# A change to a kernel

A Trainium2 kernel in Tile. Each change is traced through the code before it is run; then its result is given, and at the end why.

## The inputs

From the reference program:

~~~python
D_MODEL = 1024
BATCH = 1
SEQ = 1024
DEPTH = 1
DEC_BATCH = 8
DEC_SEQ = 16
PAST_LEN = 1024
CHUNK = 64
Q_BLOCK = 128
M_EXPAND = 2
D_INNER = M_EXPAND * D_MODEL
M_HEADDIM = 64
M_HEADS = D_INNER // M_HEADDIM
M_GROUPS = 8
M_HPG = M_HEADS // M_GROUPS
D_STATE = 128
CONV_K = 4
CONV_DIM = D_INNER + 2 * M_GROUPS * D_STATE
SSD_CHUNK = CHUNK
A_HEADS = 16
A_HEADDIM = 64
D_ATTN = A_HEADS * A_HEADDIM
IN_SIZES = (D_INNER, CONV_DIM, M_HEADS, D_ATTN, D_ATTN, D_ATTN, A_HEADS, D_ATTN, D_MODEL, D_MODEL)
D_IN = D_INNER + CONV_DIM + M_HEADS + 4 * D_ATTN + A_HEADS + 2 * D_MODEL
DN_ALPHA = (2 * DEPTH) ** 0.25
DN_BETA = (8 * DEPTH) ** -0.25
LN_EPS = 1e-5
RMS_EPS = 1e-5
kernel_name = 'hybrid_ssd_fox_stream_step'
~~~

The reference program's inputs, by name, type and shape:

~~~text
x_prompt: float32 [1, 1024, 1024]
x_sample: float32 [8, 16, 1024]
cache_k: float32 [1, 8, 1024, 16, 64]
cache_v: float32 [1, 8, 1024, 16, 64]
cache_logf: float32 [1, 8, 1024, 16]
state_ssm: float32 [1, 8, 32, 64, 128]
state_conv: float32 [1, 8, 3, 4096]
w_in: float32 [1, 1024, 12336]
conv_w: float32 [1, 4, 4096]
conv_b: float32 [1, 4096]
dt_bias: float32 [1, 32]
a_log: float32 [1, 32]
d_skip: float32 [1, 32]
mnorm_w: float32 [1, 2048]
b_f: float32 [1, 16]
b_merge: float32 [1, 2048]
w_br_m: float32 [1, 2048, 1024]
w_br_a: float32 [1, 1024, 1024]
w_out: float32 [1, 1024, 1024]
ln_g: float32 [1, 1024]
ln_b: float32 [1, 1024]
~~~

## The kernel

This version passes the check below. Parts that the changes do not touch are left out, as marked.

~~~python
from contextlib import ExitStack
import numpy as np
import concourse.bacc as bacc
import concourse.bass as bass
import concourse.tile as tile
from concourse import mybir
from concourse._compat import with_exitstack
from concourse.bass_utils import run_bass_kernel_spmd
F32 = mybir.dt.float32
F32R = mybir.dt.float32r
BF16 = mybir.dt.bfloat16
AF = mybir.ActivationFunctionType
# ... lines 13 to 15 left out
P = 128
# ... lines 17 to 38 left out
        at = {"z0": Z0 + 256 * g, "z1": Z0 + 256 * g + 128, "x0": XS0 + 256 * g, "x1": XS0 + 256 * g + 128,
              "b": B0 + 128 * g, "c": C0 + 128 * g}
# ... lines 41 to 67 left out
        at = 0
# ... lines 69 to 113 left out
def trunk_step(ctx: ExitStack, tc: tile.TileContext, I, O):
    nc = tc.nc
    ve, ac, po, te, sy = nc.vector, nc.scalar, nc.gpsimd, nc.tensor, nc.sync
    dr = ctx.enter_context(tc.tile_pool(name="dr", bufs=1, space=DRAM))
# ... lines 118 to 125 left out
        return pt_pool.get(tag, ps).tile([P, 512], F32, tag=tag, name=name, bufs=lazy.get("bufs", {}).get(tag, 2))
# ... lines 127 to 143 left out
    t_d = dr.tile([32, P, 1024], F32, name="t_d")
# ... lines 145 to 152 left out
    todo = [(I["wt"][i], scale, 1024) for i, (_, scale) in enumerate(in_tiles())]
# ... lines 154 to 165 left out
    def split(more=True):
# ... lines 167 to 171 left out
        with tc.high_priority(6000):
            if scale is None:
                ac.copy(hi[:, :cols], raw[:, :cols])
                lazy.get("sub", po).tensor_tensor(lo[:, :cols], raw[:, :cols], hi[:, :cols].bitcast(F32), ALU.subtract)
            else:
                ac.mul(hi[:, :cols], raw[:, :cols], scale)
                ve.scalar_tensor_tensor(lo[:, :cols], raw[:, :cols], scale, hi[:, :cols].bitcast(F32),
                                        ALU.mult, ALU.subtract)
# ... lines 180 to 223 left out
        at, w = CONST_COLS[n]
# ... lines 225 to 243 left out
    SUMS = ("T1", "T2", "T4", "T3")
    def weights_of(p, which):
        return I["wbr"][4 + 2 * p + which + 4 * (p // 4)]
    def sum_of(r, p, name):
        out, x, y = {"T1": ("B11", "B12", "B11"), "T2": ("B11", "B22", "B11"), "T4": ("B21", "B21", "B11"),
                     "T3": ("B12", "B22", "B12")}[name]
        ve.tensor_tensor(r[p, out], r[p, x], r[p, y], ALU.subtract)
        return r[p, out]
    def sums_in_values():
        r, made = {}, {}
        def load_raw(p):
            for n in ("B11", "B12", "B22", "B21"):
                t = r[p, n] = vp.tile([P, 512], F32, tag="wvr", name=f"ws{n}_{p}", bufs=4)[:]
                i = 512 * int(n[1]) - 512
                sy.dma_start(t, weights_of(p, int(n[2]) - 1)[:, i:i + 512])
        load_raw(0)
        yield
        for at in range(14):
            if at >= 2:
                for i, t in enumerate(made[at - 2][1:]):
                    sy.dma_start(t_d[at - 2][:, 512 * i:512 * i + 512], t.bitcast(F32))
            if 1 <= at <= 12:
                x, h, l = made[at - 1]
                ac.copy(h, x)
                po.tensor_tensor(l, x, h.bitcast(F32), ALU.subtract)
                if at % 4 == 0 and at < 12:
                    load_raw(at // 4)
            if at < 12:
                h, l = (vp.tile([P, 2 * CW], F32R, tag="xr", name=f"wt{at}{x}", bufs=3)[:, 0:512] for x in "hl")
                made[at] = (sum_of(r, at // 4, SUMS[at % 4]), h, l)
            yield
    def CP(n):
        at, w = CONST_COLS[n]
        return cpro[:, at:at + w]
    def load_x(c, k, n):
# ... lines 279 to 282 left out
        ve.tensor_tensor(X[c][1][:, ks, :], xr[:, 0:n], X[c][0][:, ks, :].bitcast(F32), ALU.subtract)
    def load_wv(k, n):
# ... lines 285 to 288 left out
        ve.tensor_tensor(wv[k][1][:, ns], raw[:], wv[k][0][:, ns].bitcast(F32), ALU.subtract)
# ... lines 290 to 292 left out
        te.matmul(d, xh, wh, start=(k == 0), stop=False)
        te.matmul(d, xh, wl, start=False, stop=False)
        te.matmul(d, xl, wh, start=False, stop=(k == KT - 1))
# ... lines 296 to 304 left out
    with tc.manual_schedule():
# ... lines 306 to 328 left out
        ve.tensor_tensor(wd[:, :, 1, :], raw, wd[:, :, 0, :].bitcast(F32), ALU.subtract)
# ... lines 330 to 378 left out
        for _ in sums:
# ... lines 380 to 383 left out
    def tables():
# ... lines 385 to 395 left out
        yield 1
# ... lines 397 to 406 left out
        for n in (13, 11, 9, 7, 5, 3, 1):
            ve.tensor_tensor(pl[:], pl[:], s2[:], ALU.mult)
            ve.tensor_scalar(pl[:], pl[:], 1.0 / n, None, ALU.add)
        ve.tensor_tensor(pl[:], pl[:], s[:], ALU.mult)
        ve.tensor_scalar(uf, uf, 0.0, None, ALU.max)
        ve.scalar_tensor_tensor(uf, pl[:], 2.0, uf, ALU.mult, ALU.add)
        uv = u[:]
        ve.tensor_copy(dtm[:], uv[:, :, 0:32])
        ve.scalar_tensor_tensor(catm[:, :, 0:32], dtm[:], -1.0,
                                alog[:, None, :].to_broadcast([P, 9, 32]), ALU.mult, ALU.mult)
        ve.tensor_scalar(catm[:, :, 32:48], uv[:, :, 32:48], -1.0, None, ALU.mult)
        sy.dma_start(O["logf"], catm[:, :, 32:48])
        yield 8
        ve.memset(sfx[:, SEQ:SEQ + 1], 0.0)
        for q in range(1, -1, -1):
            d = pt("u", f"sfx{q}")
            for j in range(4):
                te.matmul(d[:, j * P:(j + 1) * P], clf[:, 4 * q + j, :], CP("trige"), start=True, stop=True)
            for j in range(3, -1, -1):
                b = 4 * q + j
                ve.tensor_scalar(sfx[:, b * P:(b + 1) * P], d[:, j * P:(j + 1) * P],
                                 sfx[:, (b + 1) * P:(b + 1) * P + 1], None, ALU.add)
            yield 4
        po.tensor_scalar(nsf[:], sfx[:, 1:SEQ + 1], -1.0, None, ALU.mult)
        sy.dma_start(cs_d[:, 0:SEQ], nsf[:])
        yield 20
        cf = catm[:].rearrange("p b c -> p (b c)")
        q1 = pt("y", "q1")
        te.matmul(q1[:, :384], C("tri"), cf[:, :384], start=True, stop=True)
        te.matmul(q1[:, 384:432], C("bd"), cf[:, 384:432], start=True, stop=True)
        q1v = q1[:, :432].rearrange("p (b c) -> p b c", c=48)
        ve.tensor_scalar(nacum[:], q1v[:, :, 0:32], -1.0, None, ALU.mult)
        ve.tensor_copy(ckt[:], q1v[:, 0:8, 32:48])
        ac.activation(xac[:], q1v[:, 8, 0:32], AF.Exp)
        yield 2
        q2 = pt("y", "q2")
        te.matmul(q2[:, :384], CP("trigt"), cf[:, :384], start=True, stop=True)
        te.matmul(q2[:, 384:432], CP("bdgt"), cf[:, 384:432], start=True, stop=True)
        q2v = q2[:, :432].rearrange("p (b c) -> p b c", c=48)
        ac.activation(wdt[:], q2v[:, :, 0:32], AF.Exp)
        ma = pp.tile([P, 8, 32], F32, name="ma")
        ve.tensor_tensor(ma[:], catm[:, 8:9, 0:32].to_broadcast([P, 8, 32]),
                         C("smask")[:, :, None].to_broadcast([P, 8, 32]), ALU.mult)
        yield 2
        q3 = pt("y", "q3")
        te.matmul(q3[:, :384], fones[:], cf[:, :384], start=True, stop=True)
        q3v = q3[:, :384].rearrange("p (b c) -> p b c", c=48)
        ve.memset(pre[:, 0, :], 0.0)
        for b in range(1, 8):
            ve.tensor_tensor(pre[:, b, :], pre[:, b - 1, :], q3v[:, b - 1, 32:48], ALU.add)
        ve.tensor_tensor(ckt[:], ckt[:], pre[:], ALU.add)
        ac.activation(ea[:], q3v[:, :, 0:32], AF.Exp)
        yield 2
        q4 = pt("y", "q4")
        te.matmul(q4[:, :256], fones[:], ma[:].rearrange("p b h -> p (b h)"), start=True, stop=True)
        ac.activation(eas[:], q4[:, :256].rearrange("p (b h) -> p b h", h=32), AF.Exp)
        yield 2
        for c in range(NCH):
            d = pt("t", f"fm{c}")
            for j in range(3):
                b = 3 * c + j
                te.matmul(d[:48, j * P:(j + 1) * P], catm[:, b, :], C("tri") if b < 8 else C("bd"),
                          start=True, stop=True)
            ac.copy(acf[:, ch(c)], d[0:32, :CW])
            sy.dma_start(ac_d[:, ch(c)], acf[:, ch(c)])
            if c == 2:
                ve.tensor_copy(ff[:], d[32:48, 256:384])
            yield 3
        csv = cs_d[:].rearrange("(hp b e) k -> hp b e k", b=8, e=2)
        for b in range(8):
            sy.dma_start(csv[:, b, :, SEQ:], ff[:])
    def sums_aside(pool):
        r, made = {}, []
        def load_raw(p):
            for j, names in enumerate((("B11", "B21"), ("B12", "B22"))):
                t = pool.tile([P, 1024], F32, tag=f"ws{j}", name=f"ws{p}_{j}", bufs=2)
                sy.dma_start(t[:], weights_of(p, j))
                r[p, names[0]], r[p, names[1]] = t[:, 0:512], t[:, 512:1024]
        def parts(p, i, x):
            o = pool.tile([P, 1024], F32R, tag="wt", name=f"wt{p}_{i}", bufs=3)
# ... lines 487 to 496 stand in the diff
                t = s[name] = pool.tile([P, 512], F32, tag="wq", name=f"wq{p}_{i}", bufs=6)[:]
                ve.tensor_copy(t[:, 0:1], lazy["token"])
                ve.tensor_tensor(t, r[p, x], s[y] if y in s else r[p, y], ALU.subtract)
                if made:
                    parts(*made.pop(0))
# ... lines 502 to 509 stand in the diff
            lazy["token"] = t[:, 0:1]
            next(lazy["aside"], None)
    def conv_dense(ct, name, sconv, nconv):
        out, raws_ = [], []
        def evac(c, d):
            raw = spa.tile([P, PAD + 256 + 8 * SW], F32, tag="raw", name=f"raw{name}_{c}", bufs=5)
            acc = spa.tile([P, CW], F32, tag="acc", name=f"acc{name}_{c}", bufs=16)
            n = CW if c < 2 else 256
            w3, bias = cw[:, ct, 3:4], cb[:, ct:ct + 1]
            if c == 0:
                po.memset(raw[:, 0:PAD], 0.0)
            else:
                po.tensor_copy(raw[:, 0:PAD], raws_[-1][:, CW:CW + PAD])
            ac.copy(raw[:, PAD:PAD + n], d[:, :n])
            ac.activation(acc[:], d, AF.Identity, bias=bias, scale=w3)
            parts = [(acc[:, :n], lambda j: raw[:, j:j + n])]
            if c == 2:
                sv = raw[:, PAD + 256:].rearrange("p (b w) -> p b w", w=SW)
                po.tensor_copy(sv[:, :, 0:3], sconv.rearrange("p (b w) -> p b w", w=3))
                ac.copy(sv[:, :, 3:], d[:, 256:].rearrange("p (b w) -> p b w", w=16))
                parts.append((acc[:, 256:].rearrange("p (b w) -> p b w", w=16), lambda j: sv[:, :, j:j + 16]))
                po.tensor_copy(nconv[:, 0:3], raw[:, 256:259])
                po.tensor_copy(nconv[:, 3:].rearrange("p (b w) -> p b w", w=3), sv[:, :, 16:])
            for a, src in parts:
                for j in range(3):
                    ve.scalar_tensor_tensor(a, src(j), cw[:, ct, j:j + 1], a, ALU.mult, ALU.add)
            ac.activation(raw[:, :CW], acc[:], AF.Tanh)
            ve.scalar_tensor_tensor(acc[:], raw[:, :CW], 1.0, acc[:], ALU.add, ALU.mult)
            raws_.append(raw)
            aside(acc)
            out.append(acc)
        dense(X, evac)
        return out
    def silu_dense(pool, tag, name, bufs, whole=None):
        out = []
        def evac(c, d):
            if whole is None:
                z = pool.tile([P, CW], F32, tag=tag, name=f"{name}_{c}", bufs=bufs)[:]
            else:
                z = whole[:, ch(c)]
            ac.activation(z, d, AF.Tanh)
            ve.scalar_tensor_tensor(z, z, 1.0, d, ALU.add, ALU.mult)
            out.append(z)
            aside(z)
        dense(X, evac)
        return out
    def group_dense(g):
        sconv = spa.tile([P, 4, 24], F32, tag="sconv", name=f"sconv{g}", bufs=2)
        nconv = spa.tile([P, 4, 27], F32, tag="nconv", name=f"nconv{g}", bufs=2)
        sy.dma_start(sconv[:], I["state_conv"][g])
        ct = dict(x0=(2 * g, 0), x1=(2 * g + 1, 1), b=(16 + g, 2), c=(24 + g, 3))
        r = {}
        for n in GROUP_ORDER:
            if n[0] == "z":
                r[n] = silu_dense(spa, "z", f"z{g}{n}", 9)
            else:
                i, at = ct[n]
                r[n] = conv_dense(i, f"{g}{n}", sconv[:, at, :], nconv[:, at, :])
        sy.dma_start(O["conv"][g], nconv[:])
        return r
    squares = {}
    def square_sums(g, tag):
        sqs = squares.pop(g)
        pss = pt(tag, f"ss{g}")
        for c in range(NCH):
            te.matmul(pss[32 * c:32 * c + 32, :CW], ones[:], sqs[:, c, :], start=True, stop=True)
        return pss
    def square_rows(g, pss):
        srow = lazy["spb"].tile([P, CW], F32, tag="yt", name=f"srow{g}", bufs=2)
        ac.copy(srow[:96, :], pss[:96, :CW])
        for c in range(NCH):
            sy.dma_start(ss_d[g:g + 1, ch(c)], srow[32 * c:32 * c + 1, :])
    def group(g, r):
        sp = lazy["spb"]
        xs, z, Bf, Cf = [r["x0"], r["x1"]], [r["z0"], r["z1"]], r["b"], r["c"]
        s0 = sp.tile([P, 8, 256], F32, tag="s0", name=f"s0_{g}", bufs=1)
        sy.dma_start(s0[:], I["state_ssm"][g])
        hs = slice(4 * g, 4 * g + 4)
        Y = 2.25
        st = {"S": None}
        xdt, wx, bt, Sb, mm, ces, yps, cbms = {}, {}, {}, {}, {}, {}, {}, {}
        sq = {}
        def transp(b):
# ... lines 593 to 610 left out
            ve.tensor_tensor(bl, tp[:, 256:384], bh.bitcast(F32), ALU.subtract)
            ac.copy(wh, wv)
            po.tensor_tensor(wl, wv, wh.bitcast(F32), ALU.subtract)
            sy.dma_start(up_d[g], parts[:].bitcast(F32))
        def stack():
            stk = sp.tile([112, 4, 384], F32R, tag="stk", name=f"stk{g}", bufs=1)
            src = up_d[g].rearrange("(q i t) c -> i t q c", q=4, i=2)
            for i in range(2):
                for r, (b0, w0) in enumerate(((0, 256), (0, 512), (128, 256))):
# ... lines 620 to 635 left out
        def states(c):
            blks = range(3 * c, min(3 * c + 3, 8))
            dS = []
            for j, b in enumerate(blks):
# ... lines 640 to 750 left out
        def sample_state(ups):
            sv = s0[:].rearrange("p (h q i) c -> p h i q c", h=2, i=2)
            for (h, i), up in ups.items():
                part = sv[:, h, i]
                ve.tensor_tensor(part, part, up[:].rearrange("p (q c) -> p q c", q=2), ALU.add)
                yield Y / 4
        rows(0, 0)
        rows(0, 1)
        for c in range(NCH):
            for j in range(3):
                transp(3 * c + j)
                yield Y
                if c and j == 0:
# ... lines 764 to 766 left out
                    yield 2 * Y
            cbt(c)
            yield Y
            if c == 2:
                st["stk"] = stack()
                yield Y
            decay(c, 0)
            yield Y
            states(c)
            yield Y
# ... lines 777 to 783 left out
            yield Y
        yield Y + 1
        ups = readout(2)
        yield 2 * Y
        yield from sample_state(ups)
# ... lines 789 to 793 left out
    def gate_dense(j, pool, tag, bufs, queue=sy):
# ... lines 795 to 802 left out
    def q_and_gate(hp):
# ... lines 804 to 809 left out
        def evac_q(c, d):
            a, b = halves(c)
            ac.copy(qh[:, b], d[:, a])
            ve.tensor_tensor(ql[:, b], d[:, a], qh[:, b].bitcast(F32), ALU.subtract)
# ... lines 814 to 821 left out
    def keys(hp, r):
# ... lines 823 to 826 left out
        def evac_k(c, d):
# ... lines 828 to 834 left out
            ve.tensor_tensor(kl[:, b], d[:, a], kh[:, b].bitcast(F32), ALU.subtract)
# ... lines 836 to 839 left out
    def load(what, hp, half, i):
        if hp < 8:
            t = lazy["fp"].tile([P, 4, 512], F32, tag="kv", name=f"{what}c{hp}_{half}_{i}", bufs=3)
            ac.dma_start(t[:], I["cache_" + what][hp, half, i])
            kvs.append(t)
    def pair(hp, r):
# ... lines 846 to 860 left out
        def scores(j, i):
# ... lines 862 to 867 left out
            for x in range(2):
# ... lines 869 to 871 left out
                for at, (kk, qq) in enumerate(((kh, qh), (kh, ql), (kl, qh))):
# ... lines 873 to 910 left out
        def share(unit, js):
# ... lines 912 to 917 left out
            for i, j in enumerate(js):
                mb[j] = t[:, i]
        def less(j, part, parts):
# ... lines 921 to 923 left out
            ve.tensor_tensor(w, w, mb[j][:, :, None, :].to_broadcast([P, 2, k1 - k0, 256]), ALU.subtract)
# ... lines 925 to 928 left out
        def values(*js):
            o = pt("u", f"o{hp}_{js[0]}")
            for at, j in reversed(list(enumerate(js))):
# ... lines 932 to 966 left out
        def s_scores(half):
# ... lines 968 to 982 left out
            for at, (ks, src) in enumerate(((slice(0, SEQ), old[:].rearrange("p i k -> p (i k)")),
# ... lines 984 to 1028 left out
        before = lazy.pop("after", None)
# ... lines 1030 to 1033 left out
        plan = [
# ... lines 1035 to 1048 left out
            (25.5, 0.0, (last, 3), (load, "v", hp, 0, 1), (load_vt,)),
# ... lines 1050 to 1058 left out
            (37.2, 0.0, (weights, 2, 0, 3), (load, "k", hp, 1, 0)),
            (38.4, 0.0, (weights, 2, 1, 3)),
            (39.8, 0.0, (weights, 2, 2, 3), (load, "k", hp, 1, 1), (s_bias, 1)),
            (45.7, 4.4, (values, 2), (scores, 1, 0), (scores, 1, 1), (least, 1, 0)),
            (46.0, 0.0, (load, "v", hp, 1, 0)),
# ... lines 1064 to 1067 left out
            (58.9, 0.0, (load, "v", hp, 1, 1)),
# ... lines 1069 to 1073 left out
            (69.0, 0.0, (weights, 1, 0, 2), (load, "k", hp + 1, 0, 0)),
            (70.4, 0.0, (weights, 1, 1, 2)),
            (71.8, 0.0, (weights, 0, 0, 1)),
            (74.8, 7.4, (values, 0, 1), (sums, 1), (s_values, 1, 0), (s_values, 1, 1), (sums, 0), (s_norm, 1), (load, "k", hp + 1, 0, 1)),
            (81.0, 0.0, (load, "v", hp + 1, 0, 0)),
# ... lines 1079 to 1082 left out
        for i, (at, cost, *fns) in enumerate(plan):
            if i:
                yield (at - plan[i - 1][0]) / TICK
# ... lines 1086 to 1095 left out
    for _ in lazy.pop("aside"):
# ... lines 1097 to 1126 left out
    load("k", 0, 0, 0)
    load("k", 0, 0, 1)
    load("v", 0, 0, 0)
# ... lines 1130 to 1148 left out
    mp = m2.enter_context(tc.tile_pool(name="mp", bufs=1, reuse_waits="tile"))
# ... lines 1150 to 1153 left out
    def parted(slots, i, y):
        for c in range(NCH):
            h, l = slots[c][0][:, i, :], slots[c][1][:, i, :]
            ac.copy(h, y[:, ch(c)])
            ve.tensor_tensor(l, y[:, ch(c)], h.bitcast(F32), ALU.subtract)
    def load_rows(slots, delay, pace):
        ys = []
        for kt in range(4):
            ys.append(mp.tile([P, T], F32, tag="yr", name=f"yr0{kt}", bufs=4))
            sy.dma_start(ys[kt][:], ya_d[kt])
        yield delay
        for i in range(4):
            parted(slots, i, ys[i])
            yield pace
# ... lines 1168 to 1183 left out
    with tc.manual_schedule():
        flow.start(load_rows(A0, 5, 2))
        flow.step()
        after = lazy.pop("after")
        flow.after(2, after[0])
        flow.after(4, after[1])
        for j in range(GATES_SSD + 7 + GATES_FOX, 16):
            gate_dense(j, mp, "gt", 2)
        flow.drain()
    ps_stack.close()
    pt_pool.update(dict.fromkeys("tyu", ctx.enter_context(
        tc.tile_pool(name="psm", bufs=1, space=PSUM, reuse_waits="tile"))))
    lazy["bufs"] = {}
    banks += ["t", "y", "u"]
    sums_stack, raw_stack = ExitStack(), ExitStack()
    slot = {}
    ROWS = [range(4, 12), (0, 1, 2, 3, 12, 13, 14, 15)]
    def put(name, i, src):
        (h, l), at = slot[name]
        ac.copy(h[:, at + i, :], src)
        ve.tensor_tensor(l[:, at + i, :], src, h[:, at + i, :].bitcast(F32), ALU.subtract)
    c0, c1, c2 = (ch(c) for c in range(NCH))
    s4 = {}
    def send(kt, rb, pool=mp, tag="rsb"):
        y = mp.tile([P, T], F32, tag="yr", name=f"yr1{kt}", bufs=4)
        sy.dma_start(y[:], ym_d[kt])
        if kt % 2 == 0:
            rb[0] = pool.tile([P, T], F32, tag=tag, name=f"rsb{kt}", bufs=1)
            sy.dma_start(rb[0][:], rs_d[kt // 2:kt // 2 + 1, :].to_broadcast([P, T]))
        return y
    def scaled(kt, y, rb):
        ve.scalar_tensor_tensor(y[:], y[:], mcol[:, kt:kt + 1], rb[0][:], ALU.mult, ALU.mult)
    def first_rows(v):
        kts = ROWS[v]
        rb = [None]
        return [send(kts[0], rb, *(() if v else (lazy["f0"], "gs"))), send(kts[1], rb)], rb
    def load_sums(v, pair_=None):
        Xb = x_slots(f"ym{v}")
        slot.update({"A11": (Xb[0], 0), "A12": (Xb[0], 4), "A22": (Xb[1], 0), "S1": (Xb[1], 4),
                     "D1": (Xb[2], 0), "D2": (Xb[2], 4)})
        kts = ROWS[v]
        pair_, rb = pair_ or first_rows(v)
        for i in range(4):
            y0, y1 = pair_
            scaled(kts[2 * i], y0, rb)
            scaled(kts[2 * i + 1], y1, rb)
            if i < 3:
                pair_ = [send(kts[2 * i + 2], rb), send(kts[2 * i + 3], rb)]
            for name, y, c in (("D1", y0, c2), ("A11", y0, c0), ("D2", y1, c2), ("A12", y1, c0), ("A22", y1, c1)):
                put(name, i, y[:, c])
            yield 4
            ve.tensor_tensor(y1[:, c1], y0[:, c1], y1[:, c1], ALU.add)
            put("S1", i, y1[:, c1])
            ve.tensor_tensor(y0[:, c1], y0[:, c0], y0[:, c1], ALU.subtract)
            ve.tensor_tensor(y0[:, c0], y1[:, c1], y0[:, c0], ALU.subtract)
            if i < 2:
                s4[i] = mp.tile([P, CW], F32, tag="s4", name=f"s4_{v}{i}", bufs=2)[:]
                ve.tensor_tensor(s4[i], y1[:, c0], y0[:, c0], ALU.subtract)
            else:
                s4[i] = y1[:, c0]
            if i == 0:
                if v == 0:
                    for fn in after[2:]:
                        fn()
                    fox_stack.close()
                    lazy["sums"] = sums_stack.enter_context(tc.tile_pool(name="sums", bufs=1, side="right", reuse_waits="tile"))
                    lazy["raw"] = raw_stack.enter_context(tc.tile_pool(name="rawp", bufs=1, reuse_waits="tile"))
                for n in ("S2", "S3"):
                    slot[n] = (tuple(lazy["sums"].tile([P, 4, CW], F32R, tag=f"{n}{x}", name=f"{n}{x}{v}") for x in "hl"), 0)
            put("S3", i, y0[:, c1])
            put("S2", i, y0[:, c0])
            if i >= 2:
                ve.tensor_tensor(s4[i], s4[i], y0[:, c0], ALU.subtract)
            yield 4
    ORDERS = (("B11", "B21", "T1", "T2", "T4", "B12", "B22", "T3"),
              ("B11", "B21", "T1", "T2", "B12", "B22", "T4", "T3"))
    PIECES = [ORDERS[i] for i in (0, 0, 0, 0, 0, 0, 0, 1)]
    raw = {}
    def load_pair(p, which):
        q = sy
        if which == 0:
            t = wp.tile([P, 1024], F32, tag="wr", name=f"wu{p}", bufs=1)
            q.dma_start(t[:], weights_of(p, 0))
            raw[p, "B11"], raw[p, "B21"] = t[:, 0:512], t[:, 512:1024]
        else:
            for i, n in enumerate(("B12", "B22")):
                t = lazy["raw"].tile([P, 512], F32, tag=f"raw{i}", name=f"wv{p}_{i}", bufs=1)
                q.dma_start(t[:], weights_of(p, 1)[:, 512 * i:512 * i + 512])
                raw[p, n] = t[:]
    rows2 = []
    def load_second(i):
        y = mp.tile([P, T], F32, tag="yr", name=f"yr1{i}", bufs=4)[:, 0:2 * CW]
        yc = mp.tile([P, CW], F32, tag=("gt", "s4")[i % 2], name=f"yc1{i}", bufs=2)[:]
        sy.dma_start(y, ya_d[4 + i][:, 0:2 * CW])
        sy.dma_start(yc, ya_d[4 + i][:, ch(2)])
        rows2.append((y, yc))
    pieces, coming = [], []
    def prepare():
        n = len(pieces)
        if n >= lazy["limit"]:
            return
        p, name = n // 8, PIECES[n // 8][n % 8]
        t = wp.tile([P, 1024], F32R, tag=("wh", "wl")[n % 2], name=f"pc{n}")
        if name in SUMS:
            sy.dma_start(t[:].bitcast(F32), t_d[4 * p + SUMS.index(name)])
        else:
            out = raw[p, name]
            ac.copy(t[:, 0:512], out)
            po.tensor_tensor(t[:, 512:1024], out, t[:, 0:512].bitcast(F32), ALU.subtract)
        pieces.append(t)
        if p % 4 < 3:
            for which, last, gap in ((0, "B21", 4), (1, "B22", 3)):
                if name == last:
                    coming.append((n + gap, p + 1, which))
        while coming and coming[0][0] <= n:
            load_pair(*coming.pop(0)[1:])
    def product(d, n, name, first, last):
        t, ((h, l), at) = pieces[n], slot[name]
        for k in range(4):
            wh, wl = t[:, k * P:k * P + P], t[:, 512 + k * P:512 + k * P + P]
            te.matmul(d, wh, h[:, at + k, :], start=(first and k == 0), stop=False)
            te.matmul(d, wh, l[:, at + k, :], start=False, stop=False)
            te.matmul(d, wl, h[:, at + k, :], start=False, stop=(last and k == 3))
            if k % 2:
                flow.tick()
    def unit(v, steps):
        def to(j, c, d):
            a = acc[:, j, ch(c)]
            if v == 0 and (j, c) not in begun:
                begun.add((j, c))
                ac.copy(a, d)
            else:
                ve.tensor_tensor(a, a, d, ALU.add)
        def put_on(src, *jcs):
            for j, c in jcs:
                a = acc[:, j, ch(c)]
                ve.tensor_tensor(a, a, src, ALU.add)
        begun = set()
        for p in range(4):
            j1, j2 = 2 * p, 2 * p + 1
            A = {}
            order = PIECES[4 * v + p]
            def step(piece, name, where, first, last, *outs):
                if first:
                    A[where] = bank(f"u{v}{p}{where}")[:, :CW]
                product(A[where], 32 * v + 8 * p + order.index(piece), name, first, last)
                for j, c in outs:
                    to(j, c, A[where])
            for at, piece in enumerate(order):
                prepare()
                if p == 3:
                    if at == 4 - v:
                        fetch()
                    if at == 6:
                        split()
                if piece == "B11":
                    step(piece, "D1", "d1", True, False)
                    if v == 0:
                        step(piece, "A11", "m1", True, True, (j1, 0), (j2, 0), (j1, 1), (j2, 1))
                    else:
                        step(piece, "A11", "m1", True, True, (j1, 0))
                        shared = ap.tile([P, CW], F32, tag=f"alo{p % 2}", name=f"sh{p}")[:]
                        ac.copy(shared, A["m1"])
                elif piece == "B21":
                    step(piece, "D2", "d1", False, True, (j1, 2))
                    step(piece, "A12", "m2", True, True, (j1, 0))
                elif piece == "B12":
                    step(piece, "D1", "d2", True, False)
                elif piece == "B22":
                    step(piece, "D2", "d2", False, True, (j2, 2))
                    step(piece, "S4", "m3", True, True, (j2, 0))
                elif piece == "T1":
                    step(piece, "S1", "m5", True, True, (j2, 1), (j2, 0))
                elif piece == "T2":
                    if v == 0:
                        step(piece, "S2", "m6", True, True, (j2, 0), (j1, 1), (j2, 1))
                    else:
                        step(piece, "S2", "m6", True, True)
                        ve.tensor_tensor(shared, shared, A["m6"], ALU.add)
                        put_on(shared, (j2, 0))
                elif piece == "T4":
                    step(piece, "A22", "m4", True, True, (j1, 1))
                else:
                    if v == 0:
                        step(piece, "S3", "m7", True, True, (j1, 1), (j2, 1))
                    else:
                        step(piece, "S3", "m7", True, True)
                        def seventh(j1=j1, j2=j2, shared=shared, d=A["m7"]):
                            ve.tensor_tensor(shared, shared, d, ALU.add)
                            put_on(shared, (j1, 1), (j2, 1))
                        if p < 3:
                            seventh()
                        else:
                            lazy["seventh"] = seventh
                steps(p, piece)
    def unit_first(v):
        lazy["limit"] = 32 * v + 32
        load_pair(4 * v, 0)
        if v == 0:
            load_pair(0, 1)
        with tc.high_priority(6000):
            prepare()
            prepare()
    def sums_last(v):
        if v:
            load_pair(4, 1)
        prepare()
        slot["S4"] = (tuple(ap.tile([P, 4, CW], F32R, tag=f"a{x}2", name=f"s4{x}{v}") for x in ("hi", "lo")), 0)
        for i in range(4):
            put("S4", i, s4[i])
    def evac_0(j, c, d):
        ac.copy(acc[:, j, ch(c)], d)
        if c == 2:
            ac.dma_start(pa_d[0, j], acc[:, j, :])
    flow.start(load_sums(0))
    quarter(A0, evac_0, lambda: unit_first(0))
    flow.drain()
    lazy["sub"] = po
    A1 = []
    def rows_c01():
        yield 4
        for i in range(4):
            load_second(i)
        yield 12
        for c in range(2):
            A1.append(tuple(ap.tile([P, 4, CW], F32R, tag=f"a{x}{c}", name=f"ya1{x}{c}") for x in ("hi", "lo")))
        for i in range(4):
            for c in range(2):
                part(c, i, rows2[i][0][:, ch(c)])
                yield 4
    def part(c, i, y):
        h, l = A1[c][0][:, i, :], A1[c][1][:, i, :]
        ac.copy(h, y)
        ve.tensor_tensor(l, y, h.bitcast(F32), ALU.subtract)
    def rows_c2():
        A1.append(tuple(ap.tile([P, 4, CW], F32R, tag=f"a{x}2", name=f"ya1{x}2") for x in ("hi", "lo")))
        for i in range(4):
            part(2, i, rows2[i][1])
    def steps_0(p, piece):
        if p == 3 and piece == "T2":
            flow.drain()
            lazy["rows"] = first_rows(1)
        if p == 3 and piece == "B22":
            rows_c2()
    with tc.manual_schedule():
        sums_last(0)
        flow.start(rows_c01())
        todo.pop(0)
        unit(0, steps_0)
        flow.drain()
    def evac_1(j, c, d):
        n = 3 * j + c
        if n % 2:
            t = mp.tile([P, CW], F32, tag="gt", name=f"pa{j}_{c}", bufs=2)[:]
        else:
            t = lazy["raw"].tile([P, 512], F32, tag=f"raw{n // 2 % 2}", name=f"pa{j}_{c}", bufs=1)[:, 0:CW]
        ac.copy(t, d)
        ac.dma_start(pa_d[1, j][:, ch(c)], t)
    with tc.manual_schedule():
        flow.start(load_sums(1, lazy["rows"]))
        quarter(A1, evac_1, lambda: unit_first(1))
        flow.drain()
    G, U, wraw, pending, wo = {}, {}, {}, [], {}
    def seconds():
        xts = {}
        def load(j):
            G[j] = mp.tile([P, T], F32, tag="yr", name=f"pa{j}", bufs=4)
            xt = xts[j] = ap.tile([P, 4 * CW], F32, tag=f"ahi{j % 2}", name=f"pb{j}")
            sy.dma_start(G[j][:, 0:2 * CW], pa_d[0, j][:, 0:2 * CW])
            sy.dma_start(xt[:, 0:2 * CW], pa_d[1, j][:, 0:2 * CW])
            sy.dma_start(xt[:, 2 * CW:], gate_d[8 + j][:, 0:2 * CW])
        yield 6
        load(0)
        load(1)
        yield 4
        for j in range(8):
            g, x, t = G[j][:, 0:2 * CW], xts[j][:, 0:2 * CW], xts[j][:, 2 * CW:]
            yield 4
            ve.tensor_tensor(g, g, x, ALU.add)
            yield 1
            ve.scalar_tensor_tensor(g, t, 1.0, g, ALU.add, ALU.mult)
            yield 2
            if j < 6:
                load(j + 2)
            yield 2
    def final(*jcs):
        for j, c in jcs:
            count[0] += 1
            t = mp.tile([P, CW], F32, tag=("gt", "s4")[count[0] % 2], name=f"gm{j}_{c}", bufs=2)
            sy.dma_start(t[:], gate_d[j][:, ch(c)])
            pending.append((j, c, t))
    def finish(n):
        for _ in range(n):
            j, c, t = pending.pop(0)
            a = acc[:, j, ch(c)]
            ve.scalar_tensor_tensor(a, t[:], 1.0, a, ALU.add, ALU.mult)
            po.tensor_tensor(a, a, G[j][:, ch(c)], ALU.add)
    def load_late(j):
        if j % 2:
            x = wp.tile([P, 1024], F32, tag="wr", name=f"lx{j}", bufs=1)
            at = [x[:, 0:CW], x[:, CW:2 * CW]] + [op.tile([P, CW], F32, tag=f"lt{i}", name=f"lt{j}_{i}")[:] for i in range(2)]
        else:
            at = [mp.tile([P, CW], F32, tag=("gt", "s4")[i // 2], name=f"lt{j}_{i}", bufs=2)[:] for i in range(4)]
        for t, src in zip(at, (pa_d[0, j], pa_d[1, j], gate_d[8 + j], gate_d[j])):
            sy.dma_start(t, src[:, ch(2)])
            pending.append(t)
    def late(j):
        x0, x1, ta, tm = (pending.pop(0) for _ in range(4))
        a = acc[:, j, ch(2)]
        po.tensor_tensor(x0, x0, x1, ALU.add)
        ve.scalar_tensor_tensor(x0, ta, 1.0, x0, ALU.add, ALU.mult)
        ve.scalar_tensor_tensor(a, tm, 1.0, a, ALU.add, ALU.mult)
        po.tensor_tensor(a, a, x0, ALU.add)
        if j < 6:
            load_late(j + 2)
    def parts_of_u(c, ks):
# ... lines 1500 to 1502 left out
        for k in ks:
            ac.copy(h[:, k, :], acc[:, k, ch(c)])
            ve.tensor_tensor(l[:, k, :], acc[:, k, ch(c)], h[:, k, :].bitcast(F32), ALU.subtract)
    def load_wo(*ks):
        for k in ks:
            pool, tag = {2: (mp, "rsb"), 3: (ap, "alo0"), 4: (mp, "yr"), 5: (mp, "yr"), 6: (mp, "rsb"), 7: (mp, "rsb")}[k]
            wraw[k] = pool.tile([P, 1024], F32, tag=tag, name=f"wor{k}", bufs=4 if tag == "yr" else 1)
            sy.dma_start(wraw[k][:], I["w_out"][k])
    def split_wo(k):
# ... lines 1512 to 1515 left out
        ve.scalar_tensor_tensor(lo[:], wraw[k][:], 0.5, hi[:].bitcast(F32), ALU.mult, ALU.subtract)
# ... lines 1517 to 1519 left out
        at = PIECES[4 + p].index(piece)
# ... lines 1521 to 1568 left out
    for c in range(NCH):
# ... lines 1570 to 1601 left out
        for j in range(3):
# ... lines 1603 to 1608 left out
            r = mp.tile([P, T], F32, tag="yr", name=f"r{b}", bufs=4)
# ... lines 1610 to 1621 left out
            for n in range(2):
                ns = slice(512 * n, 512 * n + 512)
                ve.scalar_tensor_tensor(r[:, ns], r[:, ns], mv[:, 0:1], gb[:, 0, ns], ALU.subtract, ALU.mult)
# ... lines 1625 to 1637 left out
    def cols(m, at, n=P):
# ... lines 1639 to 1703 left out
~~~

## The check

Each version is built for the chip and then run in the instruction-level simulator with its race detector on. The run must end, and the outputs must be finite and agree with the reference within bounds. A version can fail by a data race, a semaphore race, a deadlock, NaN or inf, wrong values, a read of memory that it has not written, or a refusal by the build. The simulator fills memory that was never written with NaN and refuses most reads of bytes that still belong to an earlier tile. Tile gives a tile its slot at its first write; tiles of one tag take their slots in the order in which the code first writes them, while other ready work may be reordered; a deadlock over slots is found when the kernel is built.

## Change 1, to the kernel above

~~~diff
--- before.py
+++ after.py
@@ -487,10 +487,11 @@
             ac.copy(o[:, 0:512], x)
             po.tensor_tensor(o[:, 512:1024], x, o[:, 0:512].bitcast(F32), ALU.subtract)
             sy.dma_start(t_d[4 * p + i], o[:].bitcast(F32))
-        load_raw(3)
         load_raw(4)
+        load_raw(5)
         yield
-        for p in range(3, 8):
+        yield
+        for p in range(4, 8):
             s = {}
             for i, name in enumerate(SUMS):
                 x, y = {"T1": ("B12", "B11"), "T2": ("B22", "T1"), "T4": ("B21", "T2"), "T3": ("B22", "B12")}[name]
@@ -502,8 +503,7 @@
                 made.append((p, i, t))
                 if i == 3 and p < 6:
                     load_raw(p + 2)
-                if i < 3 or p not in (3, 5):
-                    yield
+                yield
         parts(*made.pop(0))
     def aside(t):
         if "aside" in lazy:
~~~

### Trace

1. The diff, hunk by hunk.
 - The preload in `sums_aside` changes from `load_raw(3)`, `load_raw(4)` to `load_raw(4)`, `load_raw(5)` (tags `ws0` and `ws1`, `bufs=2`).
 - A second bare `yield` is added before the loop.
 - The loop changes from `range(3, 8)` to `range(4, 8)`. This touches `r`, tags `wq` and `wt`, and the DRAM rows `t_d[4 * p + i]`.
 - The conditional `yield` becomes unconditional.

2. Is every `r[p, ...]` loaded before it is used?
 - Before the loop, p = 4 and p = 5 are loaded.
 - At p = 4, i = 3, `if i == 3 and p < 6: load_raw(p + 2)` loads 6. At p = 5, i = 3 it loads 7. At p = 6 and 7 nothing is loaded.
 - Pairs 4 to 7 are all present, each under its own names `B11`, `B21`, `B12`, `B22`.

3. Do the slots of `ws0` and `ws1` hold?
 - Two buffers hold pairs 4 and 5. Pair 6 takes pair 4's slot.
 - Its load is written after the last `ve.tensor_tensor` of p = 4, namely T3, which reads `B22` and `B12`. The copies in `parts` read the `wq` result `t`, not the raw pair.
 - Nothing written later reads pair 4, so its release does not depend on the new load. This closes.

4. Do the `wq` slots and `made` stay consistent?
 - On the first trip (p = 4, i = 0) `made` is empty, so no `parts` runs, and `made.append((p, i, t))` leaves one entry.
 - Each later trip pops one and appends one. On the middle trip p = 6, i = 0, `parts(5, 3, ...)` runs.
 - The last trip is p = 7, i = 3. The closing `parts(*made.pop(0))` then handles (7, 3).
 - T2 reads `s["T1"]` and T4 reads `s["T2"]`, within the six `wq` buffers. This closes.

5. Do the yields still fit their consumer?
 - Before: 1 + 20 − 2 = 19 yields. After: 2 + 16 = 18.
 - `next(lazy["aside"], None)` tolerates exhaustion, and `for _ in lazy.pop("aside"):` runs any remainder.
 - `lazy["token"]` is set by `aside` just before its `next`, and the extra initial yield only delays its first use. The place that starts the generator is left out, but one more yield cannot bring the use of the token forward. This closes.

6. Which rows of `t_d` are now written, and by whom?
 - `sums_aside` writes `t_d[4 * p + i]` for p = 4..7, which is rows 16 to 31.
 - `sums_in_values` loops `for at in range(14)` and creates sums only under `if at < 12`, with `at // 4` equal to 0, 1, 2. Its stores go to `t_d[at - 2]` for at = 2..13, rows 0 to 11. Its later loads are `if at % 4 == 0 and at < 12: load_raw(at // 4)`, that is at = 4 and 8, pairs 1 and 2.
 - Rows 12 to 15 belonged to p = 3 of the old `range(3, 8)`. The diff does not extend `sums_in_values` to 16 sums, so no printed line writes these four rows.
 - The left-out lines are unchanged parts. The old loop already supplied p = 3, and no printed line points to a second writer there.

7. Are rows 12 to 15 read?
 - `prepare` sets `p, name = n // 8, PIECES[n // 8][n % 8]`. For n = 24..31, p = 3.
 - `lazy["limit"]` is 32 * 0 + 32 = 32 in unit 0, so these pieces are prepared.
 - With `PIECES[3] = ORDERS[0]`, the order is B11, B21, T1, T2, T4, B12, B22, T3. At n = 26, name T1, `sy.dma_start(t[:].bitcast(F32), t_d[4 * p + SUMS.index(name)])` reads `t_d[12]`. Then n = 27 reads row 13, n = 28 row 14 and n = 31 row 15.
 - `t_d` is `dr.tile([32, P, 1024], F32, name="t_d")`, one DRAM tile. With no write to these rows, no dependency makes the read wait and nothing can deadlock there. The bytes are the simulator's NaN fill.

8. What follows from the read?
 - `product` would use these pieces as stationary operands for p = 3, j1 = 6 and j2 = 7. `to` and the additions would carry the NaN into `acc[:, 6]` and `acc[:, 7]`.
 - The Trainium skill's TensorE page describes the matmul as `lhsT.T @ rhs`, so a NaN in the stationary tile reaches the product. NaN is therefore a consequence, and the unwritten DRAM read comes before it.

9. Weighing. Slots, raw pairs and yield counts close in steps 2 to 5. The handover is incomplete: `sums_aside` drops p = 3 while `sums_in_values` still ends at p = 2. The read of `t_d[12]` at n = 26 has no writer on any schedule. The forecast is a read of never-written memory, met first at that DMA. NaN in the products ranks second as its result.

Verdict before the run: it reads memory that it has not written, or goes out of bounds (chance of passing: 3 in 100).

### Result

The version produced NaN or inf.

~~~text
NonfiniteError: t_d_80 has 131072 nan elements, 100%
~~~

## Trying a fix

Steps 6 and 7 found this fault. The message's 131072 nan elements are 128 * 1024, one whole row of `t_d`, which fits `t_d[12]` read at n = 26. Its writer belongs in `sums_in_values`, whose four bounds must grow from 12 sums to 16.

~~~diff
--- before.py
+++ after.py
@@ -259,15 +259,15 @@
         load_raw(0)
         yield
-        for at in range(14):
+        for at in range(18):
             if at >= 2:
                 for i, t in enumerate(made[at - 2][1:]):
                     sy.dma_start(t_d[at - 2][:, 512 * i:512 * i + 512], t.bitcast(F32))
-            if 1 <= at <= 12:
+            if 1 <= at <= 16:
                 x, h, l = made[at - 1]
                 ac.copy(h, x)
                 po.tensor_tensor(l, x, h.bitcast(F32), ALU.subtract)
-                if at % 4 == 0 and at < 12:
+                if at % 4 == 0 and at < 16:
                     load_raw(at // 4)
-            if at < 12:
+            if at < 16:
                 h, l = (vp.tile([P, 2 * CW], F32R, tag="xr", name=f"wt{at}{x}", bufs=3)[:, 0:512] for x in "hl")
                 made[at] = (sum_of(r, at // 4, SUMS[at % 4]), h, l)
~~~

Pair 3 is loaded at `at` = 12, summed at 12 to 15 and stored at 14 to 17, so rows 12 to 15 get data. The `wvr` and `xr` slots rotate as before, with no added space. Four more yields must be drained; `for _ in sums:` likely does that before the pool closes. The remaining risk is the left-out stepping of this generator and its sharing of `xr` with other loads. Chance of passing: 88 in 100.

The patched version passed the check.

The pass confirms that rows 12 to 15 now have a writer and that the four extra yields of `sums_in_values` fit; the patched version was not run on a chip. The patch cures the fault and keeps the whole change. It gives up nothing of it: pair 3 moves to the earlier generator. That `for _ in sums:` drains the added yields was a guess at left-out lines. The four edits were tested only together.

## Why change 1 failed

The rule comes from the code and the check's text: memory never written is filled with NaN, so each `t_d` row that `prepare` reads needs a store before it. Before the change, `load_raw(3)` and `range(3, 8)` in `sums_aside` supplied rows 12 to 15.

A chip would be harmed too (not run): the DMA would bring in whatever those DRAM rows held, and the matmuls for j = 6 and 7 would use it as weights.

The trace in hindsight. The cause was reached; the kind of failure forecast was not. Steps 6 and 7 decided it, and their counts hold on recounting, as do the 18 yields of step 5.

Step 9 is false where it says "The forecast is a read of never-written memory" and that "NaN in the products ranks second". The message reports NaN in `t_d` itself, not a product. Step 7 already had the right fact, "the simulator's NaN fill".

Step 6 rested partly on left-out lines having no second writer. The fully NaN row supports that, and so does the pass of the patched version once `sums_in_values` writes these rows.

To carry over. When a change moves part of a producer's range between generators, list every row written by each and every row read; a DRAM row read without a writer can be reported as NaN at that tensor.
